# A change to a kernel

A Trainium2 kernel in raw Bass. Each change is traced through the code before it is run; then its result is given, and at the end why.

## The inputs

From the reference program:

~~~python
D_MODEL = 1024
BATCH = 1
SEQ = 256
DEPTH = 2
N_A_LAYERS = DEPTH // 2
N_B_LAYERS = DEPTH - N_A_LAYERS
MIX_W = D_MODEL
MEM_LEN = 256
MEM_HEADS = 4
MEM_HEAD_DIM = 64
MEM_W = MEM_HEADS * MEM_HEAD_DIM
SEQ_MIX_W = MIX_W - MEM_W
HGRN_EXPAND = 128
HGRN_HEADS = SEQ_MIX_W // HGRN_EXPAND
HGRN_DK = HGRN_EXPAND
HGRN_DV = SEQ_MIX_W // HGRN_HEADS
HGRN_CHUNK = 64
SB_HEAD_DIM = 64
SB_HEADS = SEQ_MIX_W // SB_HEAD_DIM
SB_BLOCK = 128
A_IN_W = 4 * SEQ_MIX_W + MEM_W
B_IN_W = SEQ_MIX_W + MEM_W
N_GROUPS = 4
EXPERTS_PER_GROUP = 4
N_EXPERTS = N_GROUPS * EXPERTS_PER_GROUP
TOP_K_IN_GROUP = 2
D_EXPERT = 256
DEEPNORM_ALPHA = (2 * DEPTH) ** 0.25
DEEPNORM_BETA = (8 * DEPTH) ** -0.25
LN_EPS = 1e-5
RMS_EPS = 1e-6
DEPTH_2 = 1
N_MIXERS = 2
N_ATTN_LAYERS = (DEPTH_2 + N_MIXERS - 1) // N_MIXERS
N_SSM_LAYERS = DEPTH_2 // N_MIXERS
ATTN_HEAD_DIM = 64
ATTN_HEADS = D_MODEL // ATTN_HEAD_DIM
Q_BLOCK = 128
SSM_EXPAND = 2
SSM_D_INNER = SSM_EXPAND * D_MODEL
SSM_HEAD_DIM = 64
def setup_inputs(seed=0):
    out = dict(first_inputs(seed))
    for name, value in second_inputs(seed + 1).items():
        if name != "x":
            out[name + "_2"] = value
    return out
def setup_inputs(seed=0):
    import zlib
    import numpy as np
    out = dict(_drawn_inputs(seed))
    spreads = {}
    factors = {'mem': 3.185,
     'a_gnorm': 8.0,
     'w_mem_kv': 3.141,
     'b_group': 8.0,
     'b_router': 8.0,
     'ln_mix_b_2': 2.844,
     'ffn_conv_b_2': 8.0,
     'ln_ffn_b_2': 2.956,
     'ple_b_gate_2': 24.108}
    for name, (base, spread) in spreads.items():
        noise = np.random.default_rng([zlib.crc32(name.encode()), seed]).standard_normal(out[name].shape)
        drawn = base * np.exp(spread * noise) if base else spread * noise
        out[name] = __import__('jax').numpy.asarray(drawn.astype(out[name].dtype))
    for name, factor in factors.items():
        out[name] = (out[name] * factor).astype(out[name].dtype)
    return out
~~~

## The kernel

This version passes the check below. Parts that the changes do not touch are left out, as marked.

~~~python
import math
from contextlib import ExitStack
import concourse.bass as bass
from concourse import mybir
F32 = mybir.dt.float32
F32R = mybir.dt.float32r
I32 = mybir.dt.int32
I8 = mybir.dt.int8
ALU = mybir.AluOpType
ACT = mybir.ActivationFunctionType
AX = mybir.AxisListType.X
P = 128
D = 1024
T = 256
TB = T // P
KC = D // P
SEQ_W = 768
# ... lines 18 to 36 left out
HALF = 2048
RING = 4
# ... lines 39 to 51 left out
SLABS = 3 * RING
# ... lines 53 to 66 left out
def kept_at(layer, s):
# ... lines 68 to 70 left out
    j, part = divmod(s - RING, 2)
    return ("hi", "lo")[part], (base + j) % RING
def landed_at(layer, n):
    turn, s = divmod(n, SLABS)
# ... lines 75 to 92 left out
O_ROWS = {1: ((0, 1, 6, 7), (2, 3, 4, 5)), 2: ((0, 1, 2, 3), (4, 5, 6, 7))}
UNITS = {}
_order = []
def _unit(name, h, n, banks, who):
    UNITS[name] = (h, n, banks, who)
# ... lines 98 to 129 left out
    last = {}
# ... lines 131 to 134 left out
class Tally:
    def __init__(self, eng, sem):
        self.eng, self.sem, self.n, self.dyn = eng, sem, 0, None
# ... lines 138 to 141 left out
    def settle(self, but=0):
        n = self.n - but
        self.eng.wait_ge(self.sem, n if self.dyn is None else self.dyn + n)
# ... lines 145 to 152 left out
def build(nc, a, out, FAST_LIMIT=SLOTS):
    ctx = ExitStack()
    with ctx:
# ... lines 156 to 162 left out
        def sem(name):
            if name not in sems:
                sems[name] = ctx.enter_context(nc.semaphore(name))
            return sems[name]
        raw = sb("raw", [P, RING, HALF])
        w_hi = sb("w_hi", [P, RING, HALF], F32R)
        w_lo = sb("w_lo", [P, RING, HALF], F32R)
        x_res = sb("x_res", [P, TB, D])
        xt = sb("xt", [P, 2, KC, T], F32R)
        xt_hi, xt_lo = xt[:, 0, :, :], xt[:, 1, :, :]
        mixed = sb("mixed", [P, TB, D])
        gain = sb("gain", [P, 2, D])
        mt_hi = sb("mt_hi", [P, KC, T], F32R)
        mt_lo = sb("mt_lo", [P, KC, T], F32R)
# ... lines 177 to 187 left out
        before = sb("before", [P, P])
# ... lines 189 to 224 left out
        psum = ctx.enter_context(nc.psum_tensor("psum", [P, 8, 512], F32))
# ... lines 226 to 239 left out
        r_beta = ar(8192, 2, KC, 20)
        r_part = ar(8512, 2, 4, 20)
        x_hi, x_lo = (t[:].rearrange("p (b k) t -> p b (k t)", b=TB) for t in (xt_hi, xt_lo))
        xt_raw = ar(0, KC, T)
        bias_sb, bias_fox = ar(1536, P), ar(1664, P)
        logits_t = ar(8192, T)
        pl_bias = ar(7680, D)
# ... lines 247 to 254 stand in the diff
        lo_split = sem("lo_split")
        half_used = sem("half_used")
        drained_a, drained_v = sem("drained_a"), sem("drained_v")
        tr_done, tr_hi, tr_lo = sem("tr_done"), sem("tr_hi"), sem("tr_lo")
# ... lines 259 to 261 left out
        def w_half(h, part):
            return part[:, h % RING, :]
        slab_in = [sem(f"slab_in{i}") for i in range(SLABS - RING)]
        slab_used = sem("slab_used")
        def slab(layer, n):
            part, slot = kept_at(layer, n % SLABS)
            return {"raw": raw, "hi": hi_as_raw, "lo": lo_as_raw}[part][:, slot, :]
        def slab_sem(layer, n):
            part, slot = kept_at(layer, n % SLABS)
# ... lines 271 to 277 left out
        def _(sp):
            def send(slot, dst_src):
                for dst, src in dst_src:
                    sp.dma_start(dst, src).then_inc(raw_in[slot], 16)
            def fm(w, col):
                v = w.rearrange("(k p) n -> p k n", p=P)[:, :, col:col + 256]
                return lambda r: [(r.rearrange("p (k n) -> p k n", k=8)[:, 4 * i:4 * i + 4, :],
                                   v[:, 4 * i:4 * i + 4, :]) for i in range(2)]
# ... lines 286 to 297 left out
            def put(make):
                nonlocal h
                if h >= RING:
                    sp.wait_ge(lo_split, h - RING + 1)
                if slab_freed("raw", h):
                    sp.wait_ge(slab_used, slab_freed("raw", h))
                if h - RING in NATIVE:
                    sp.wait_ge(sem("native_used"), NATIVE.index(h - RING) + 1)
                send(h % RING, make(raw[:, h % RING, :]))
                h += 1
            def experts(layer):
# ... lines 309 to 312 left out
                for n, (kind, e, half) in enumerate(STREAM):
                    s = n % SLABS
                    if layer == 0 and n == SLABS - 2:
                        sp.wait_ge(sem("counted"), 2)
                    if n >= SLABS:
                        sp.wait_ge(slab_used, len(STREAM) * layer + both(n - SLABS))
                    elif s < RING:
                        sp.wait_ge(lo_split, base - RING + s + 1)
                    else:
                        sp.wait_ge(half_used, base - RING + (s - RING) // 2 + 1)
                    r, landed = slab(layer, n), slab_sem(layer, n)
                    if kind == "G":
                        for i in range(2):
                            cs = slice(HALF // 2 * i, HALF // 2 * i + HALF // 2)
                            sp.dma_start(r[:, cs], gate_up[e, half, :, cs]).then_inc(landed, 16)
                    else:
                        v = r.rearrange("p (k n) -> p k n", k=2)
                        for i in range(2):
                            sp.dma_start(v[:, i, :], wd[e, :, i, :]).then_inc(landed, 16)
            def gains(g, b, n):
                if n:
                    sp.wait_ge(ln_done, 4 * n)
                for i, v in enumerate((g, b)):
# ... lines 336 to 352 stand in the diff
                for half in range(2):
                    put(tm(wa, 2 * SEQ_W + 512 * j, half))
            put(fm(wa, 4 * SEQ_W))
            for half in range(2):
                put(fm(a["w_mem_kv"][0], MEM_W * half))
            put(fm(a["w_mem_kv"][1], MEM_W))
            for layer in range(2):
                if layer:
# ... lines 361 to 368 left out
                    for half in range(2):
                        for j in range(2):
                            put(tm_rows(a["w_o"][1], 512 * j, O_ROWS[1][half]))
                else:
                    for half in range(2):
                        for j in range(2):
                            put(tm(a["w_o"][0], 512 * j, half))
                    put(fm(a["w_mem_kv"][1], 0))
# ... lines 377 to 383 stand in the diff
                    put(tm(wc, 2 * D + 512 * j, half))
            for j in range(4):
                put(fm(wc, 256 * j))
                put(fm(wc, D + 256 * j))
            for half in range(2):
                for j in range(2):
                    put(tm(a["attn_w_out_2"][0], 512 * j, half))
            put(rows(a["ple_w_proj_2"][0], 0))
# ... lines 392 to 398 stand in the diff
                put(fm(wu2, 256 * j))
            for j in range(FC // 2):
                put(rows(a["ffn_w_down_2"][0], 2 * j))
            gains(a["ln_ffn_g_2"][0], a["ln_ffn_b_2"][0], 5)
            for j in range(2):
                for half in range(2):
                    put(tm(a["ple_w_gate_2"][0], 512 * j, half))
            assert h == HALVES
            out_v = out[0].rearrange("(b p) d -> p b d", p=P)
            for n, (b, at, width) in enumerate(GATE_TILES):
                sp.wait_ge(sem("result"), n + 1)
                cs = slice(at, at + width)
                sp.dma_start(out_v[:, b, cs], x_res[:, b, cs]).then_inc(out_in, 16)
            sp.wait_ge(out_in, 16 * len(GATE_TILES))
# ... lines 413 to 424 left out
        def _(pool):
# ... lines 426 to 455 left out
            pool.nop().then_inc(consts, 1)
# ... lines 457 to 469 left out
            pool.nop().then_inc(consts, 1)
            pool.wait_ge(small_in, 96)
# ... lines 472 to 480 left out
            pool.nop().then_inc(sem("r_sums_in"), 1)
# ... lines 482 to 528 left out
        ends = {UNITS[u][0] + UNITS[u][1] - 1: u for u in _order}
# ... lines 530 to 564 left out
        def _(pe):
            def mm(o, l, r, start, stop, skip=False):
                return pe.matmul(o, l, r, start=start, stop=stop, skip_group_check=skip)
            def free(name):
                for u in free_waits(name):
                    for who, s in (("a", drained_a), ("v", drained_v)):
                        if who in UNITS[u][3]:
                            pe.wait_ge(s, drained_by(u, who))
            def passes(hi, lo, whi, wlo):
# ... lines 574 to 595 stand in the diff
                                  n == 2 * KC - 1 and i == 2, skip=True)
# ... lines 597 to 602 stand in the diff
                    tm256_block(name, b, xh, xl, after)
            def tm256_block(name, b, xh, xl, after=nothing, ks=range(KC)):
                h, _, banks, _ = UNITS[name]
                pe.wait_ge(lo_split, h + 1)
                wh, wl = (w_half(h, w).rearrange("p (k n) -> p k n", k=8) for w in (w_hi, w_lo))
                for k in ks:
                    ts = slice(P * b, P * b + P)
                    for i, (x, w) in enumerate(passes(xh[:, k, ts], xl[:, k, ts], wh[:, k, :], wl[:, k, :])):
                        last = mm(psum[:, banks[0], 256 * b:256 * b + 256], x, w,
                                  b == 0 and k == 0 and i == 0, b == 1 and k == KC - 1 and i == 2, skip=True)
                    if (b, k) == (1, KC - 1):
                        last.then_inc(half_used, 1)
                    after((KC * b + k + 1) / (2 * KC))
            def tm_half(h, half, banks, xh, xl, after=nothing):
                pe.wait_ge(lo_split, h + 1)
                wh, wl = (w_half(h, w).rearrange("p (k n) -> p k n", k=4) for w in (w_hi, w_lo))
                for b in range(TB):
                    for kk in range(4):
# ... lines 621 to 624 left out
                        if (b, kk) == (1, 3):
                            last.then_inc(half_used, 1)
                        after((4 * b + kk + 1) / 8)
            def tm_block(h, half, b, bank, xh, xl, fresh=True):
                pe.wait_ge(lo_split, h + 1)
                wh, wl = (w_half(h, w).rearrange("p (k n) -> p k n", k=4) for w in (w_hi, w_lo))
                ts = slice(P * b, P * b + P)
                for kk in range(4):
                    k = 4 * half + kk
                    for i, (x, w) in enumerate(passes(xh[:, k, ts], xl[:, k, ts], wh[:, kk, :], wl[:, kk, :])):
                        last = mm(psum[:, bank, :], x, w, fresh and k == 0 and i == 0, k == KC - 1 and i == 2,
                                  skip=True)
                if b:
                    last.then_inc(half_used, 1)
# ... lines 639 to 641 left out
            def mark(banks):
                for bank in banks:
                    mm(psum[:, bank, :], zeros_r[:], zeros_r[:].rearrange("p (o n) -> p o n", o=1)
                       .to_broadcast([P, 4, P]), True, True, skip=True).then_inc(sem("marked"), 1)
            def turn(s, src, chunk0, n=4):
                if s >= 2:
                    pe.wait_ge(tr_lo, s - 1)
                bank = 4 + 2 * (s % 2)
                for c in range(n):
                    for b in range(TB):
                        k = chunk0 + c
                        last = pe.transpose(psum[:, bank + c // 2, T * (c % 2) + P * b:T * (c % 2) + P * b + P],
                                            src[:, b, P * k:P * k + P], ident[:])
                last.then_inc(tr_done, 1)
            def turn_block(s, n, b):
                pe.wait_ge(tr_lo, s)
# ... lines 658 to 663 left out
            def turn_part(s, n, b, c):
                pe.wait_ge(tr_lo, s)
# ... lines 666 to 669 left out
            def native_block(h, half, bank, after=nothing):
                pe.wait_ge(raw_in[h % RING], 32 * fills(h))
                pe.wait_ge(sem("plain_in"), NATIVE.index(h) + 1)
                w = raw[:, h % RING, :].rearrange("p (k n) -> p k n", k=4)
                for kk in range(4):
                    last = mm(psum[:, bank, :], x_plain[:, 4 * half + kk, :], w[:, kk, :], half == 0 and kk == 0,
                              half == 1 and kk == 3, skip=True)
                    if kk == 3:
                        last.then_inc(sem("native_used"), 1)
                    after(kk)
            def keep_busy(n, bank):
                for _ in range(n):
                    mm(psum[:, bank, :], zeros_r[:], zeros_r[:].rearrange("p (o n) -> p o n", o=1)
                       .to_broadcast([P, 4, P]), True, True)
# ... lines 684 to 690 stand in the diff
                                            p_in_t[:, b, P * c:P * c + P], ident[:])
                last.then_inc(tr_done, 1)
            pe.wait_ge(consts, 1)
            keep_busy(9, 4)
            pe.wait_ge(consts, 2)
            pe.wait_ge(sem("x_in0"), 16)
# ... lines 697 to 707 stand in the diff
                fm_half(f"A_F{j}", xt_hi, xt_lo)
            pe.wait_ge(tr_lo, 4)
            def a_step(st):
                p, i = divmod(st, STEPS)
                if i <= len(LEVELS):
                    pe.wait_ge(sem("x_ready"), decayed(st))
                else:
                    pe.wait_ge(drained_a, drained_by(f"A_Q{p}", "a"))
# ... lines 716 to 733 left out
            for n, h in enumerate(A_HALVES):
                name = next(u for u in _order if UNITS[u][0] <= h < UNITS[u][0] + UNITS[u][1])
                due = [3 * n]
                def step_after(share):
                    while due[0] < min(3 * n + int(3 * share + 1e-6), N_STEPS):
                        a_step(due[0])
                        due[0] += 1
                if name.startswith("A_IG"):
                    if h == UNITS[name][0]:
# ... lines 743 to 751 stand in the diff
                rows = slice(64 * (h % 2), 64 * (h % 2) + 64)
                for b in range(TB):
                    last = mm(psum[:, bank, T * b:T * b + T], qm[rows, h // 2, P * b:P * b + P],
                              mem_k[rows, layer, h // 2, :], True, True)
# ... lines 756 to 778 left out
            for p in range(3):
                for hh in range(2):
                    h = 2 * p + hh
                    cs = slice(P * h, P * h + P)
# ... lines 783 to 818 left out
            def project_chunks(layer, ks, b, js=(0, 1)):
                at, chunks = (0, B_CHUNK) if layer == 1 else (8, list(range(KC)))
                order = O_ROWS[layer][0] + O_ROWS[layer][1]
                for j in js:
                    for k in ks:
# ... lines 824 to 826 left out
                        pe.wait_ge(lo_split, h + 1)
# ... lines 828 to 830 left out
                        wh, wl = (w_half(h, w).rearrange("p (k n) -> p k n", k=4)[:, kk, :] for w in (w_hi, w_lo))
# ... lines 832 to 834 left out
                        if b and kk == 3:
                            last.then_inc(half_used, 1)
# ... lines 837 to 869 left out
            def experts(layer):
# ... lines 871 to 881 left out
                def between(share):
                    if share == 1 / 16:
                        turn_raw(0, 1)
                    if share == 3 / 16:
                        raw_logits(0, 1)
                    if share == 9 / 16:
# ... lines 888 to 894 stand in the diff
                    raw_logits(1, 1)
                    keep_busy(8, 7)
                    count_chosen()
                    keep_busy(5, 7)
# ... lines 899 to 935 left out
                def scatter(p, blocks=range(TB)):
                    for c in range(2):
                        for y, ready in zip(y_of(p), ("y_hi", "y_lo")):
                            pe.wait_ge(s[ready], 2 * p + c + 1)
                            for b in blocks:
                                scatter_block(p, c, y, b)
                def part(p, c, b):
                    for y, ready in zip(y_of(p), ("y_hi", "y_lo")):
                        pe.wait_ge(s[ready], 2 * p + c + 1)
# ... lines 945 to 947 left out
                def close_sums():
                    for c in range(2):
                        part(PAIRS - 2, c, 0)
                    for c in range(2):
                        part(PAIRS - 1, c, 0).then_inc(sem("moe_done"), 1)
# ... lines 953 to 958 left out
                    for c in range(2):
                        part(PAIRS - 3, c, 1).then_inc(sem("moe_done"), 1)
# ... lines 961 to 1009 left out
                def hooks(p):
                    g = p // 2
                    def after(k):
                        if k != 2:
                            return
                        if p == 0 and layer == 0:
                            pe.wait_ge(drained_a, drained_by("MK1", "a"))
                        if p == 1:
                            pe.wait_ge(s["perm_out"], 1)
                        if p % 2 == 0:
                            gates_of(g)
                        turn_perm(p)
                        if p == 1:
                            pe.wait_ge(h_ready, pair_of(layer, 1))
                        if p < 2:
                            gather_two(p)
                        else:
                            scatter(p - 2, range(TB) if p - 2 < PAIRS - HELD else range(1))
                        if p:
                            pe.wait_ge(s["gates_out"], g + 1)
                            pe.wait_ge(s["perm_out"], p + 1)
                            turn_h(p - 1)
                        if p > 1 and g < GROUPS - 1:
                            gather_two(p)
# ... lines 1034 to 1160 left out
            def middle(u):
# ... lines 1162 to 1167 left out
                for hh in range(2):
                    o, sp = psum[:, slot(u) + hh, :], b_s[:, p % 2, hh, :]
# ... lines 1170 to 1185 left out
            def weighted_values(u, p, w):
                for n, cols, out_cols in ((0, slice(0, T), slice(0, T)), (1, slice(T, 384), slice(P, T))):
                    for hh in range(2):
                        cs = slice(64 * (2 * p + hh), 64 * (2 * p + hh) + 64)
# ... lines 1190 to 1228 left out
            def turn_sums(share):
                if share != 0.5:
                    return
                pe.wait_ge(sem("c_out"), 1)
# ... lines 1233 to 1239 stand in the diff
                if p % 2 == 0:
                    pe.wait_ge(drained_a, drained_by(f"C_Q{p // 2}", "a"))
                    pe.wait_ge(drained_v, drained_by(f"C_K{p // 2}", "v"))
                if p >= 3:
                    pe.wait_ge(sem("unit_taken"), 8 + p - 2)
                o = [psum[:, slot(p) + hh, :] for hh in range(2)]
                rows = [slice(64 * hh, 64 * hh + 64) for hh in range(2)]
# ... lines 1247 to 1250 left out
                for hh in range(2):
                    h = 2 * p + hh
                    mm(o[hh][:, 0:384], c_pick[:, h:h + 1].to_broadcast([P, P]), c_rows,
                       False, False, skip=True)
# ... lines 1255 to 1285 left out
            def row_block(h, b, xh, xl, bank, first, last_one, after=nothing):
                pe.wait_ge(lo_split, h + 1)
                wh, wl = (w_half(h, w).rearrange("p (k n) -> p k n", k=2) for w in (w_hi, w_lo))
# ... lines 1289 to 1299 left out
                if b:
                    last.then_inc(half_used, 1)
# ... lines 1302 to 1322 left out
            def up_pair(j, h, i=None):
                for q in range(2):
                    pe.wait_ge(lo_split, h + q + 1 if i is None else i * 4 + (h + q + 1))
                    wh, wl = (w_half(h + q, w).rearrange("p (k n) -> p k n", k=8) for w in (w_hi, w_lo))
# ... lines 1327 to 1333 left out
                    last.then_inc(half_used, 1)
# ... lines 1335 to 1347 left out
            def gate_tile(n, after=nothing):
# ... lines 1349 to 1351 left out
                for k in range(KC):
                    h = AT["PG"] + 2 * (at // 512) + k // 4
                    if k % 4 == 0:
                        split_ready(SETS["L5"] + 2 * b + k // 4)
                        pe.wait_ge(lo_split, h + 1)
                    ws = slice(at % 512, at % 512 + width)
                    wh, wl = (w_half(h, w).rearrange("p (k n) -> p k n", k=4)[:, k % 4, ws] for w in (w_hi, w_lo))
                    for i, (x, w) in enumerate(passes(xt_hi[:, k, ts], xt_lo[:, k, ts], wh, wl)):
                        last = mm(o, x, w, k == 0 and i == 0 and n < len(GATE_TILES) - 1, k == KC - 1 and i == 2,
                                  skip=True)
                    after(k)
                last.then_inc(sem("gate_done"), 1)
            def turn_second(k):
# ... lines 1365 to 1371 stand in the diff
            keep_busy(1, 4)
            gate_tile(0)
            gate_tile(1, turn_second)
            for n in range(2, len(GATE_TILES)):
                gate_tile(n)
        @block.scalar
        def _(act):
            own = Tally(act, sem("act_own"))
            done = [0]
            def fn(o, i, f, **kw):
                return act.activation(o, i, f, **kw)
            limit = [AT["E0"]]
            def round_to(upto):
                while done[0] < min(upto, limit[0]):
                    h = done[0]
                    act.wait_ge(raw_in[h % RING], 32 * fills(h))
                    if h >= RING:
                        act.wait_ge(half_used, h - RING + 1)
                    if slab_freed("hi", h):
                        act.wait_ge(slab_used, slab_freed("hi", h))
                    fn(w_half(h, w_hi), w_half(h, raw), ACT.Copy).then_inc(hi_split, 1)
                    done[0] += 1
            def used(h):
                round_to(h + 1 + AHEAD)
                act.wait_ge(half_used, h + 1)
            def split_set(s):
                act.wait_ge(tr_done, s + 1)
                dst, c0 = (mt_hi, 4 * (s - 2)) if s in (2, 3) else (xt_hi, 4 * (s % 2))
                fn(dst[:, c0:c0 + 4, :].rearrange("p k t -> p (k t)"),
                   psum[:, 4 + 2 * (s % 2):6 + 2 * (s % 2), :].rearrange("p b n -> p (b n)"), ACT.Copy)\
                    .then_inc(tr_hi, 1)
            def split_block(s, b):
                for c in range(2):
                    act.wait_ge(tr_done, s + 2 * b + c + 1)
                    fn(of_block(xt_hi, b)[:, c, :, :], turned(b)[:, c, :, :], ACT.Copy).then_inc(tr_hi, 1)
            def copy_unit(name, dst, bank, scale=1.0, f=ACT.Copy):
                used(UNITS[name][0] + UNITS[name][1] - 1)
                fn(dst, psum[:, bank, 0:dst.free_size()], f, scale=scale).then_inc(drained_a, 1)
            def set_sum(b, j, alpha):
# ... lines 1411 to 1423 stand in the diff
                .then_inc(small_in, 16)
# ... lines 1425 to 1432 stand in the diff
                copy_unit(f"A_Q{j}", pair(hq, j), UNITS[f"A_Q{j}"][2][0], f=ACT.Silu)
            act.preload_act_table_set("natural_log_exp_and_others")
            split_set(2)
            split_set(3)
            act.wait_ge(small_in, 96)
            for v, w in small_parts(0):
                last = fn(v, w, ACT.Copy)
# ... lines 1440 to 1488 left out
            for n, h in enumerate(A_HALVES):
                for st in range(max(3, 3 * n), min(3 * n + 3, N_STEPS)):
                    a_exp(st)
                if h - 1 in ends and h > A_HALVES[0]:
                    a_drain(ends[h - 1])
# ... lines 1494 to 1519 left out
            def experts(layer):
# ... lines 1521 to 1532 left out
                def round_x(b):
                    act.wait_ge(ln_done, 8 * layer + 2 * b + 2)
                    act.wait_ge(half_used, AT[f"O{layer}"] + 4)
                    fn(x_hi[:, b, :], x_res[:, b, :], ACT.Copy).then_inc(sem("x_rounded"), 1)
# ... lines 1537 to 1650 left out
            def first(u):
# ... lines 1652 to 1761 left out
            def ff_pair(j, i=None):
# ... lines 1763 to 1767 left out
                else:
                    hh = h + 3
                    act.wait_ge(raw_in[hh % RING], at(32 * fills(hh), 32))
                    act.wait_ge(half_used, at(hh - RING + 1, 4))
                    fn(w_half(hh, w_hi), w_half(hh, raw), ACT.Copy).then_inc(hi_split, 1)
                    act.wait_ge(half_used, at(h + 1, 4))
# ... lines 1774 to 1787 left out
                else:
                    hh = h + 4
                    act.wait_ge(raw_in[hh % RING], at(32 * fills(hh), 32))
                    act.wait_ge(half_used, at(hh - RING + 1, 4))
                    fn(w_half(hh, w_hi), w_half(hh, raw), ACT.Copy).then_inc(hi_split, 1)
                act.wait_ge(sem("ff_conv"), at(j + 1, 2))
                fn(ff_g[:, j % 2, :], ff_t[:, j % 2, :], ACT.Gelu).then_inc(sem("ff_gelu"), 1)
                act.wait_ge(half_used, at(h + 2, 4))
# ... lines 1796 to 1802 left out
            def row_round(j):
                if j >= 4:
                    act.wait_ge(half_used, AT["DN"] + j - 3)
                q = 2 * (j % 4)
                fn(mt_hi[:, q:q + 2, :].rearrange("p k t -> p (k t)"), ff_a[:, 2 * j:2 * j + 2, :]
                   .rearrange("p k t -> p (k t)"), ACT.Copy).then_inc(sem("fa_hi"), 1)
# ... lines 1809 to 1833 left out
        def _(dve):
            own = Tally(dve, sem("dve_own"))
            done = [0]
            def split_half(h, up):
                dve.wait_ge(hi_split, up)
                return dve.tensor_tensor(w_half(h, w_lo), w_half(h, raw), w_half(h, w_hi).bitcast(F32),
                                         ALU.subtract).then_inc(lo_split, 1)
            limit = [AT["E0"]]
            def split_to(upto):
                while done[0] < min(upto, limit[0]):
                    h = done[0]
                    if h >= RING:
                        dve.wait_ge(half_used, h - RING + 1)
                    if slab_freed("lo", h):
                        dve.wait_ge(slab_used, slab_freed("lo", h))
                    split_half(h, h + 1)
                    done[0] += 1
            def used(h, ahead=AHEAD):
                split_to(h + 1 + ahead)
                dve.wait_ge(half_used, h + 1)
            def rest(o, whole, hi):
                return dve.tensor_tensor(o, whole, hi.bitcast(F32), ALU.subtract)
            def split_set(s):
                dve.wait_ge(tr_hi, s + 1)
                if s in (2, 3):
                    hi, lo, c0 = mt_hi, mt_lo, 4 * (s - 2)
                else:
                    hi, lo, c0 = xt_hi, xt_lo, 4 * (s % 2)
                flat = "p k t -> p (k t)"
                rest(lo[:, c0:c0 + 4, :].rearrange(flat),
                     psum[:, 4 + 2 * (s % 2):6 + 2 * (s % 2), :].rearrange("p b n -> p (b n)"),
                     hi[:, c0:c0 + 4, :].rearrange(flat)).then_inc(tr_lo, 1)
            def split_block(s, b):
                for c in range(2):
                    dve.wait_ge(tr_hi, s + 2 * b + c + 1)
                    rest(of_block(xt_lo, b)[:, c, :, :], turned(b)[:, c, :, :], of_block(xt_hi, b)[:, c, :, :])\
                        .then_inc(tr_lo, 1)
            def copy_unit(name, dst, bank, scale=None, ahead=AHEAD):
                used(UNITS[name][0] + UNITS[name][1] - 1, ahead)
                src = psum[:, bank, 0:dst.free_size()]
                if scale is None:
# ... lines 1875 to 1877 left out
                ins.then_inc(drained_v, 1)
            def pair(v, p):
                return v[:, 2 * p:2 * p + 2, :].rearrange("p h t -> p (h t)")
            dve.wait_ge(consts, 3)
# ... lines 1882 to 1895 stand in the diff
            dve.tensor_scalar(c_pick[:], c_pick[:].bitcast(F32), -1.0, None, ALU.mult)\
                .then_inc(sem("pick_ready"), 1)
            split_to(AT["A_F"] + 3)
            split_set(2)
            split_set(3)
            dve.wait_ge(small_h, 1)
            for (lo, whole), (hi, _) in zip(small_parts(1), small_parts(0)):
                last = rest(lo, whole, hi)
            last.then_inc(small_l, 1)
            def forget(j):
                if j:
                    dve.wait_ge(sem("g_ready"), j)
                dve.wait_ge(half_used, AT["A_F"] + j + 1)
# ... lines 1909 to 1947 left out
            def a_scale(st):
# ... lines 1949 to 1953 left out
                dve.wait_ge(drained_a, drained_by(f"A_Q{p}", "a"))
# ... lines 1955 to 1997 left out
            for n, h in enumerate(A_HALVES):
                for st in range(3 * n, min(3 * n + 3, N_STEPS)):
                    if 3 <= st + 1 < N_STEPS and st != 3:
                        a_logs(st + 1)
                    if st >= 4:
                        a_scale(st)
                    if st:
# ... lines 2005 to 2011 stand in the diff
                if n == 0:
                    a_logs(4)
                    a_scale(3)
                if h < A_HALVES[-1]:
                    split_to(h + AHEAD)
# ... lines 2017 to 2062 left out
            def norm(n, eps, ready, then, between=0, upto=0, scaled=0):
                first = 3 + 2 * n
# ... lines 2065 to 2074 left out
                def shift(b):
                    dve.wait_ge(rstd_ready, first + b + 1)
                    for c in range(2):
                        cs = slice(512 * c, 512 * c + 512)
# ... lines 2079 to 2081 left out
                for b in range(TB):
# ... lines 2083 to 2089 left out
                    dve.wait_ge(gain_in, 32 * (n + 1))
# ... lines 2091 to 2100 left out
            def expert_norm(n, ready, s, base):
                first = 3 + 2 * n
                for b in range(TB):
# ... lines 2104 to 2110 left out
                    dve.wait_ge(gain_in, 32 * (n + 1))
# ... lines 2112 to 2115 left out
                    dve.wait_ge(rstd_ready, first + b + 1)
# ... lines 2117 to 2130 left out
            def projected(layer):
                def ready(b, c=0):
# ... lines 2133 to 2148 left out
            def mix_norm(layer):
                n, ready = 2 * layer, projected(layer)
# ... lines 2151 to 2163 left out
                def shift(b):
                    dve.wait_ge(rstd_ready, 3 + 2 * n + b + 1)
                    for c in range(2):
                        cs = slice(512 * c, 512 * c + 512)
# ... lines 2168 to 2378 left out
            rest(c_rows[32:48, P:384], psum[32:48, 6, 0:T], c_rows[32:48, P:384]).then_inc(sem("c_split"), 1)
            dve.wait_ge(tr_hi, SETS["p"] + 1)
            rest(ht_lo[:, 0, :, :].rearrange("p k t -> p (k t)"), psum[:, 7, :],
                 ht_hi[:, 0, :, :].rearrange("p k t -> p (k t)")).then_inc(tr_lo, 1)
# ... lines 2383 to 2415 left out
            dve.nop().then_inc(sem("ff_free"), 2)
            norm(4, LN_EPS, projected(2), then=SETS["L4"])
            split_to(AT["UP"] + 3)
            def ff_pair(j, i=None):
# ... lines 2420 to 2427 left out
                else:
                    hh = h + 3
                    dve.wait_ge(half_used, at(hh - RING + 1, 4))
# ... lines 2431 to 2446 left out
                if i is None:
                    split_to(h + 2 + AHEAD)
                    dve.wait_ge(half_used, h + 2)
                else:
                    hh = h + 4
                    dve.wait_ge(half_used, at(hh - RING + 1, 4))
                    split_half(hh, at(hh + 1, 4))
                    dve.wait_ge(half_used, at(h + 2, 4))
# ... lines 2455 to 2469 left out
            def row_rest(j):
                dve.wait_ge(sem("fa_hi"), j + 1)
                q = 2 * (j % 4)
                rest(mt_lo[:, q:q + 2, :].rearrange("p k t -> p (k t)"),
                     ff_a[:, 2 * j:2 * j + 2, :].rearrange("p k t -> p (k t)"),
                     mt_hi[:, q:q + 2, :].rearrange("p k t -> p (k t)")).then_inc(sem("fa_lo"), 1)
# ... lines 2476 to 2479 left out
            for j in range(FC // 2):
                split_to(min(AT["DN"] + j + 4, AT["PG"] + 2))
                if j + 4 < FC // 2:
                    row_rest(j + 4)
            def downed(b, c):
                if b == 0:
                    dve.wait_ge(sem("down_b0"), 1)
# ... lines 2487 to 2493 stand in the diff
                dve.wait_ge(sem("gate_done"), n + 1)
                dve.tensor_tensor(pl_s[:, 2 * b + at // 512, cs], psum[:, GATE_BANK[n], 0:width],
                                  pl_bias[:, at:at + width], ALU.add).then_inc(sem("pl_sum"), 1)
            def gate_out(n):
                b, at, width = GATE_TILES[n]
                cs = slice(at, at + width)
# ... lines 2500 to 2502 left out
                dve.tensor_tensor(x_res[:, b, cs], x_res[:, b, cs], s, ALU.add).then_inc(sem("result"), 1)
# ... lines 2504 to 2542 left out
~~~

## The check

Each version is built for the chip and then run in the instruction-level simulator with its race detector on. The run must end, and the outputs must be finite and agree with the reference within bounds. A version can fail by a data race, a semaphore race, a deadlock, NaN or inf, wrong values, a read of memory that it has not written, or a refusal by the build. The simulator fills memory that was never written with NaN and refuses most reads of bytes that still belong to an earlier tile.

## Change 1, to the kernel above

~~~diff
--- before.py
+++ after.py
@@ -247,8 +247,8 @@
         p_in_t = ar(8704, TB, 256)
         pp = [mem_k[:].rearrange("p l c t -> p (l c t)"), mem_v[:].rearrange("p l m c -> p (l m c)")]
         raw_in = [sem(f"raw_in{i}") for i in range(RING)]
-        mem_in, small_in, gain_in = sem("mem_in"), sem("small_in"), sem("gain_in")
-        p_in, gnorm_in, c_moved, out_in = sem("p_in"), sem("gnorm_in"), sem("c_moved"), sem("out_in")
+        side_in, small_in, gain_in = sem("side_in"), sem("small_in"), sem("gain_in")
+        rows_in, out_in = sem("rows_in"), sem("out_in")
         consts = sem("consts")
         consts_r = sem("consts_r")
         hi_split = sem("hi_split")
@@ -336,17 +336,17 @@
                     sp.dma_start(gain[:, i, :], v.rearrange("(o d) -> o d", o=1).to_broadcast([P, D]))\
                         .then_inc(gain_in, 16)
             wa = a["a_w_in"][0]
-            first = fm(wa, 0)(raw[:, 0, :])
-            for c in range(2):
-                cs = slice(512 * c, 512 * c + 512)
-                sp.dma_start(x_res[:, :, cs], a["x"][0].rearrange("(b p) d -> p b d", p=P)[:, :, cs])\
-                    .then_inc(sem(f"x_in{c}"), 16)
-                sp.dma_start(*first[c]).then_inc(raw_in[0] if c else sem("first_in"), 16)
-            sp.nop().then_inc(raw_in[0], 16)
-            h = 1
-            for j in range(1, 3):
-                put(fm(wa, 256 * j))
-            sp.dma_start(mixed[:], a["mem"][0].rearrange("(b p) d -> p b d", p=P)).then_inc(mem_in, 16)
+            for j in range(3):
+                first = fm(wa, 256 * j)(raw[:, j, :])
+                for c in range(2):
+                    if j == 0:
+                        cs = slice(512 * c, 512 * c + 512)
+                        sp.dma_start(x_res[:, :, cs], a["x"][0].rearrange("(b p) d -> p b d", p=P)[:, :, cs])\
+                            .then_inc(sem(f"x_in{c}"), 16)
+                    sp.dma_start(*first[c]).then_inc(raw_in[j] if c else sem(f"first_in{j}"), 16)
+                sp.nop().then_inc(raw_in[j], 16)
+            h = 3
+            sp.dma_start(mixed[:], a["mem"][0].rearrange("(b p) d -> p b d", p=P)).then_inc(side_in, 16)
             for j in range(3):
                 put(fm(wa, SEQ_W + 256 * j))
             for j in range(3):
@@ -377,7 +377,7 @@
                     sp.wait_ge(sem("mixed_ready"), 4)
                 gains(a["ln_mix_g"][layer], a["ln_mix_b"][layer], 2 * layer)
                 experts(layer)
-            sp.dma_start(p_in_t, a["p_2"][0, 0].rearrange("(b p) d -> p b d", p=P)).then_inc(p_in, 16)
+            sp.dma_start(p_in_t, a["p_2"][0, 0].rearrange("(b p) d -> p b d", p=P)).then_inc(side_in, 16)
             wc = a["attn_w_in_2"][0]
             for j in range(2):
                 for half in range(2):
@@ -392,7 +392,7 @@
             gains(a["ln_mix_g_2"][0], a["ln_mix_b_2"][0], 4)
             sp.wait_ge(sem("logits"), 1)
             sp.dma_start(pl_bias, a["ple_b_gate_2"][0].rearrange("(o d) -> o d", o=1).to_broadcast([P, D]))\
-                .then_inc(sem("pl_bias_in"), 16)
+                .then_inc(rows_in, 16)
             wu2 = a["ffn_w_up_2"][0]
             for j in range(FC // 2):
                 put(fm(wu2, FFN + 256 * j))
@@ -574,22 +574,15 @@
                 return ((hi, whi), (hi, wlo), (lo, whi))
             def nothing(share):
                 pass
-            def fm_half(name, xh, xl, s=None, after=nothing):
+            def fm_half(name, xh, xl, after=nothing):
                 h, _, banks, _ = UNITS[name]
                 free(name)
                 if h:
                     pe.wait_ge(lo_split, h + 1)
-                fm_products(h, banks[0], xh, xl, s, after)
-            def fm_products(h, bank, xh, xl, s=None, after=nothing):
+                fm_products(h, banks[0], xh, xl, after)
+            def fm_products(h, bank, xh, xl, after=nothing):
                 wh, wl = (w_half(h, w).rearrange("p (k n) -> p k n", k=8) for w in (w_hi, w_lo))
-                order = [(c, k) for c in range(2) for k in range(KC)]
-                if s is not None:
-                    order.sort(key=lambda v: v[1] // 4)
-                for n, (c, k) in enumerate(order):
-                    if s is not None and c == 0 and k % 4 == 0:
-                        if h == 0:
-                            pe.wait_ge(*((sem("first_lo"), 1) if k == 0 else (lo_split, 1)))
-                        split_ready(s + k // 4)
+                for n, (c, k) in enumerate([(c, k) for c in range(2) for k in range(KC)]):
                     ws = slice(P * c, P * c + P)
                     for i, (x, w) in enumerate(passes(xh[:, k, :], xl[:, k, :], wh[:, k, ws], wl[:, k, ws])):
                         last = mm(psum[:, bank, T * c:T * c + T], w, x, n == 0 and i == 0,
@@ -597,6 +590,25 @@
                     if n == 2 * KC - 1:
                         last.then_inc(half_used, 1)
                     after((n + 1) / (2 * KC))
+            def first_half(name, after=nothing):
+                h, _, (bank,), _ = UNITS[name]
+                free(name)
+                wh, wl = (w_half(h, w).rearrange("p (k n) -> p k n", k=8) for w in (w_hi, w_lo))
+                for part in range(2):
+                    for x, ready, w, (split, n) in (
+                            (xt_hi, tr_hi, wh, (hi_split if part else sem("first_hi"), h + 1)),
+                            (xt_lo, tr_lo, wh, (hi_split if part else sem("first_hi"), h + 1)),
+                            (xt_hi, tr_lo, wl, (lo_split if part else sem("first_lo"), h + 1))):
+                        pe.wait_ge(split, n)
+                        pe.wait_ge(ready, part + 1)
+                        for c in range(2):
+                            for k in range(4 * part, 4 * part + 4):
+                                begins = part == 0 and w is wh and x is xt_hi and (c, k) == (0, 0)
+                                ends = part == 1 and w is wl and (c, k) == (1, KC - 1)
+                                last = mm(psum[:, bank, T * c:T * c + T], w[:, k, P * c:P * c + P], x[:, k, :],
+                                          begins, ends, skip=True)
+                            after(part, w is wh and x is xt_hi, c)
+                last.then_inc(half_used, 1)
             def tm256(name, xh, xl, after=nothing):
                 free(name)
                 for b in range(TB):
@@ -684,7 +696,7 @@
             def split_ready(s):
                 pe.wait_ge(tr_lo, s + 1)
             def turn_p():
-                pe.wait_ge(p_in, 16)
+                pe.wait_ge(side_in, 32)
                 for c in range(2):
                     for b in range(TB):
                         last = pe.transpose(psum[:, 7, T * c + P * b:T * c + P * b + P],
@@ -697,11 +709,15 @@
             turn(0, x_res, 0)
             keep_busy(3, 0)
             pe.wait_ge(consts, 3)
-            pe.wait_ge(sem("x_in1"), 16)
-            turn(1, x_res, 4)
+            def turn_rest(part, first, c):
+                if (part, first, c) == (0, True, 0):
+                    pe.wait_ge(sem("x_in1"), 16)
+                    turn(1, x_res, 4)
+            def go_on(part, first, c):
+                pass
             for j in range(3):
-                fm_half(f"A_Q{j}", xt_hi, xt_lo, 0)
-            pe.wait_ge(mem_in, 16)
+                first_half(f"A_Q{j}", go_on if j else turn_rest)
+            pe.wait_ge(side_in, 16)
             turn(2, mixed, 0)
             turn(3, mixed, 4)
             for j in range(3):
@@ -743,9 +759,9 @@
                         free(name)
                     tm_half(h, h - UNITS[name][0], UNITS[name][2], xt_hi, xt_lo, step_after)
                 elif name == "A_QM":
-                    fm_half(name, xt_hi, xt_lo, None, step_after)
+                    fm_half(name, xt_hi, xt_lo, step_after)
                 elif name == "MK0":
-                    fm_half(name, mt_hi, mt_lo, None, step_after)
+                    fm_half(name, mt_hi, mt_lo, step_after)
                 else:
                     tm256(name, mt_hi, mt_lo, step_after)
             def mem_scores(layer, qm, h, bank):
@@ -888,7 +904,7 @@
                         count_chosen()
                 raw_logits(layer, 0)
                 if layer == 0:
-                    fm_half("MK1", mt_hi, mt_lo, None, between)
+                    fm_half("MK1", mt_hi, mt_lo, between)
                 else:
                     turn_raw(1, 1)
                     keep_busy(3, 7)
@@ -1233,7 +1249,7 @@
                 for b in range(TB):
                     last = pe.transpose(psum[:, 6, P * b:P * b + P], c_c[:, b, :], ident[:])
                 last.then_inc(sem("c_turned"), 1)
-            fm_half("C_K0", xt_hi, xt_lo, None, turn_sums)
+            fm_half("C_K0", xt_hi, xt_lo, turn_sums)
             pe.wait_ge(sem("c_split"), 2)
             pe.wait_ge(sem("pick_ready"), 1)
             def fox_scores(p):
@@ -1365,7 +1381,7 @@
                 if k == 5:
                     turn_block(SETS["L5"], 5, 1)
             pe.wait_ge(sem("pp_out"), 2)
-            pe.wait_ge(sem("pl_bias_in"), 16)
+            pe.wait_ge(rows_in, 32)
             keep_busy(3, 4)
             turn_block(SETS["L5"], 5, 0)
             mm(psum[:, GATE_BANK[-1], 0:LAST_WIDTH], ones[0:1, :], pl_bias[0:1, D - LAST_WIDTH:D], True, False, skip=True)
@@ -1411,13 +1427,16 @@
                 fn(psum[:, 2 * b + j, :], x_res[:, b, 512 * j:512 * j + 512], ACT.Copy, scale=alpha)\
                     .then_inc(sem("sums_set"), 1)
             act.preload_act_table_set("silu_and_others")
-            split_set(0)
-            act.wait_ge(sem("first_in"), 16)
-            fn(w_hi[:, 0, 0:HALF // 2], raw[:, 0, 0:HALF // 2], ACT.Copy).then_inc(sem("first_hi"), 1)
-            split_set(1)
-            act.wait_ge(raw_in[0], 32)
-            fn(w_hi[:, 0, HALF // 2:], raw[:, 0, HALF // 2:], ACT.Copy).then_inc(hi_split, 1)
-            done[0] = 1
+            for h in range(3):
+                if h == 0:
+                    split_set(0)
+                act.wait_ge(sem(f"first_in{h}"), 16)
+                fn(w_hi[:, h, 0:HALF // 2], raw[:, h, 0:HALF // 2], ACT.Copy).then_inc(sem("first_hi"), 1)
+                if h == 0:
+                    split_set(1)
+                act.wait_ge(raw_in[h], 32)
+                fn(w_hi[:, h, HALF // 2:], raw[:, h, HALF // 2:], ACT.Copy).then_inc(hi_split, 1)
+            done[0] = 3
             act.dma_start(small_w[:, 0:2, :], a["r_weights"]).then_inc(small_in, 16)
             act.dma_start(small_w[:, 2, 0:128], a["f_weights"]).then_inc(small_in, 16)
             act.dma_start(r_bias[:], a["r_bias"].rearrange("(o l) e -> o l e", o=1).to_broadcast([P, 2, 20]))\
@@ -1425,8 +1444,7 @@
             act.dma_start(f_bias[:], a["attn_b_f_2"].to_broadcast([P, 16])).then_inc(small_in, 16)
             act.dma_start(conv[:], a["conv"]).then_inc(small_in, 16)
             act.dma_start(ln_fm[:], a["ln_fm"]).then_inc(small_in, 16)
-            act.dma_start(gain[:, 0, 0:SEQ_W], a["a_gnorm"].to_broadcast([P, SEQ_W])).then_inc(gnorm_in, 16)
-            round_to(3)
+            act.dma_start(gain[:, 0, 0:SEQ_W], a["a_gnorm"].to_broadcast([P, SEQ_W])).then_inc(rows_in, 16)
             def pair(v, p):
                 return v[:, 2 * p:2 * p + 2, :].rearrange("p h t -> p (h t)")
             for j in range(3):
@@ -1882,14 +1900,17 @@
             dve.tensor_copy(ident_r[:], ident[:])
             dve.tensor_copy(bias_sb_r[:], bias_sb[:])
             dve.tensor_copy(bias_fox_r[:], bias_fox[:]).then_inc(consts_r, 1)
-            split_set(0)
-            dve.wait_ge(sem("first_hi"), 1)
-            rest(w_lo[:, 0, 0:HALF // 2], raw[:, 0, 0:HALF // 2], w_hi[:, 0, 0:HALF // 2]).then_inc(sem("first_lo"), 1)
-            split_set(1)
-            dve.wait_ge(hi_split, 1)
-            rest(w_lo[:, 0, HALF // 2:], raw[:, 0, HALF // 2:], w_hi[:, 0, HALF // 2:]).then_inc(lo_split, 1)
-            done[0] = 1
-            split_to(3)
+            for h in range(3):
+                if h == 0:
+                    split_set(0)
+                dve.wait_ge(sem("first_hi"), h + 1)
+                rest(w_lo[:, h, 0:HALF // 2], raw[:, h, 0:HALF // 2], w_hi[:, h, 0:HALF // 2])\
+                    .then_inc(sem("first_lo"), 1)
+                if h == 0:
+                    split_set(1)
+                dve.wait_ge(hi_split, h + 1)
+                rest(w_lo[:, h, HALF // 2:], raw[:, h, HALF // 2:], w_hi[:, h, HALF // 2:]).then_inc(lo_split, 1)
+            done[0] = 3
             dve.tensor_tensor(f_both[0:32, :], ident[0:32, 0:16], ident[0:32, 16:32], ALU.add)\
                 .then_inc(sem("both_ready"), 1)
             own.link(dve.tensor_tensor(c_pick[:], ident[:, 0:16], ident[:, 32:48], ALU.add))
@@ -2005,7 +2026,7 @@
                         a_merge(st - 1)
                 if 3 * n < N_STEPS <= 3 * n + 3:
                     dve.wait_ge(drained_a, drained_by("A_IG2", "a"))
-                    dve.wait_ge(gnorm_in, 16)
+                    dve.wait_ge(rows_in, 16)
                     dve.tensor_tensor(hg[:], hg[:], gain[:, 0, 0:SEQ_W].rearrange("p (o n) -> p o n", o=1)
                                       .to_broadcast([P, TB, SEQ_W]), ALU.mult).then_inc(sem("gate_ready"), 1)
                     a_merge(N_STEPS - 1)
@@ -2487,7 +2508,7 @@
                 else:
                     dve.wait_ge(half_used, AT["DN"] + FC // 2)
             norm(5, LN_EPS, downed, then=SETS["L5"], between=AT["PG"] + 3, scaled=HALVES)
-            dve.wait_ge(sem("pl_bias_in"), 16)
+            dve.wait_ge(rows_in, 32)
             def gate_sum(n):
                 b, at, width = GATE_TILES[n]
                 cs = slice(at % 512, at % 512 + width)
~~~

### Trace

1. Hunks in order.
   - Names: `mem_in`, `p_in`, `gnorm_in` and `c_moved` go; `side_in` and `rows_in` arrive.
   - SP start: halves 0 to 2 are each sent as two pieces on `first_in{j}` and `raw_in[j]`, plus a nop of 16; `h = 3`. The `mem` and `p_2` loads count on `side_in`, `pl_bias` on `rows_in`.
   - PE: `fm_half` and `fm_products` lose `s`. New `first_half` reads `xt_hi`, `xt_lo` and slots 0..2 of `w_hi`, `w_lo`, and waits on `first_hi`, `first_lo`, `hi_split`, `lo_split`, `tr_hi`, `tr_lo`. `turn(1, ...)` moves into a hook. `turn_p`, the `mem` wait and the bias wait take the new names.
   - ACT and DVE: a loop over three halves in two pieces each, `done[0] = 3`. The gnorm load and its wait, and the DVE bias wait, use `rows_in`.

2. SP loop. For j=0, c=0: x columns 0..511 go to `x_in0`, then weights k 0..3 to `first_in0`. For c=1: x columns 512..1023 go to `x_in1`, k 4..7 to `raw_in[0]`. For j=1 and 2 only weights are sent. Each `raw_in[j]` gets 16 from a DMA and 16 from the nop, total 32. Can ACT's wait for 32 pass before the DMA lands? The nop alone gives 16, and the Trainium skill's DMA page says that only the full 16 of a DMA means its data landed; 32 needs both. The first piece is not covered by that count, but ACT waits for `first_in{h}` at 16 before reading it. The column split fits: view "p (k n)" with k=8 and n=256 puts k 0..3 in columns 0..1023, which is `HALF // 2`.

3. Ring continuity. The next `put` has h=3, slot 3, with `h >= RING` false. Then h=4 waits `lo_split` at 1 and refills slot 0; its two DMAs bring `raw_in[0]` to 64. For slot 1, h=5 waits `lo_split` at 2, an increment on the second DVE subtract of half 1, behind the first subtract on the same in-order engine and behind ACT's `hi_split` at 2. That is the arrangement slot 0 had already, and the reads are finished on both engines.

4. Could the new ACT, DVE and PE orders form a cycle? PE does `turn(0)`, giving `tr_done` 1. ACT `split_set(0)` gives `tr_hi` 1, then `first_in0`, `first_hi` 1, then it waits `tr_done` 2. PE in `first_half("A_Q0")`, part 0, first product, waits `first_hi` 1 and `tr_hi` 1, both already supplied. It runs c=0, k 0..3, then the hook waits `x_in1` and runs `turn(1)`, giving `tr_done` 2. Nothing between needs `hi_split` or `tr_hi` 2. ACT then proceeds to `tr_hi` 2 and `hi_split` 1. DVE: `tr_lo` 1, `first_hi` 1, `first_lo` 1, `tr_hi` 2, `tr_lo` 2, `hi_split` 1, `lo_split` 1. PE's second product waits `tr_lo` 1, its third `first_lo` 1, then part 1 waits `hi_split` 1, `tr_hi` 2, `tr_lo` 2, `lo_split` 1. All are supplied, so no cycle.

5. Middle and last trips, j=1 and 2. ACT needs `first_in1`, then `raw_in[1]` at 32; it gives `first_hi` 2 and `hi_split` 2, then 3 and 3. DVE follows with `first_lo` and `lo_split` 2, 3. PE waits h+1 each time: 2, 3. `tr_hi` at 1 or 2 is long met. With `done[0] = 3` the next `round_to` and `split_to` take half 3 with `hi_split` and `lo_split` 4, so counts stay continuous. ACT's small-load DMAs now follow these splits; none of the steps that ACT passes first depends on `small_in`.

6. PSUM group. `begins` is true once: part 0, `wh`, `xt_hi`, (0,0). It clears the bank's bits, per the PSUM page of the Trainium skill, so c=1's first product, sent later without the flag, overwrites, and everything else adds. The three zero matmuls of `keep_busy(3, 0)` leave bits that this clears. `ends` is true on the very last matmul: part 1, `wl`, c=1, k=7. Per region there are 8 k values times three products: hi·hi, lo·hi, hi·lo, the same sum as `passes`. `w is wh` and `x is xt_hi` compare the same objects placed in the tuple, so the tests work.

7. Bank conflicts from the earlier start. The old code waited `tr_lo` before the first A_Q0 matmul; the new one waits only `tr_hi` 1, so DVE may still be reading banks 4 and 5. Could A_Q0 use one of them? The bank table is left out, but `turn(2)` writes banks 4 and 5 after the A_Q units, waiting only for `tr_lo` 1 and no drain, and `turn(3)` uses 6 and 7 likewise. In passing code the A_Q banks must therefore lie elsewhere. `turn(1)` now interleaves with an open group, but in banks 6 and 7, which nobody reads until `tr_done` 2. ACT writes `xt_hi` chunks 4..7 while PE reads 0..3: disjoint.

8. Weight reuse. `half_used` rises once per half on the last matmul, and the tensor page says matmuls complete in program order. ACT for h=4 waits `half_used` 1: all six product passes over slot 0 are done.

9. Merged semaphores. `side_in`: can the `p_2` load meet PE's wait for 16? SP issues it after both `experts` calls and `mixed_ready` at 4, behind weight slots that PE had to release long after that wait. Then `turn_p` waits 32, both loads. `rows_in`: gnorm from ACT gives 16. DVE's wait for 16 lies in layer A; SP adds the other 16 only after `logits` at 1, in the later fox layer, and after ring slots that DVE had split since. Waits for 32 on PE and DVE need both. Two issuing queues share one semaphore here; their increments are separated by that chain, and the count is full at each wait.

10. Names and callers. Printed calls that passed `None` are all amended. `c_moved` has no printed use; left-out lines could hold one, or an old-name wait, but nothing printed shows it. Semaphore names go from six removed to five added, so that budget does not grow. Operands keep their dtypes: F32R weights and activations, with `rest` bitcasting the hi part.

11. Weighing: the riskiest new access is the first product of A_Q0, reading `xt_hi` chunks 0..3 and `w_hi` columns 0..1023 before the lo halves exist. It is closed by `pe.wait_ge(split, n)` on `first_hi` and `pe.wait_ge(ready, part + 1)` on `tr_hi`. The remaining doubt is over left-out uses of removed names and the shared DMA semaphore. The forecast is a pass.

Verdict before the run: it passes the check (chance of passing: 85 in 100).

### Result

The version passed the check. It also gave the right result on a Trainium2 chip.

## Why change 1 passed

A near version failed with a semaphore race:

~~~text
SemaphoreRace: Activation (I-6905) waits for semaphore $136 first_in >= 16, which can be met by SP (I-68) (incremented it to 16) and also by SP (I-75) (incremented it to 48): on hardware the wait may pass after either.
~~~

From that version to this one (the hunks that bear on the fault; 9 others are left out):

~~~diff
--- before.py
+++ after.py
@@ -344,8 +344,8 @@
                         sp.dma_start(x_res[:, :, cs], a["x"][0].rearrange("(b p) d -> p b d", p=P)[:, :, cs])\
                             .then_inc(sem(f"x_in{c}"), 16)
-                    sp.dma_start(*first[c]).then_inc(raw_in[j] if c else sem("first_in"), 16)
+                    sp.dma_start(*first[c]).then_inc(raw_in[j] if c else sem(f"first_in{j}"), 16)
                 sp.nop().then_inc(raw_in[j], 16)
             h = 3
-            sp.dma_start(mixed[:], a["mem"][0].rearrange("(b p) d -> p b d", p=P)).then_inc(mem_in, 16)
+            sp.dma_start(mixed[:], a["mem"][0].rearrange("(b p) d -> p b d", p=P)).then_inc(side_in, 16)
             for j in range(3):
                 put(fm(wa, SEQ_W + 256 * j))
@@ -1431,5 +1431,5 @@
                 if h == 0:
                     split_set(0)
-                act.wait_ge(sem("first_in"), 16 * (h + 1))
+                act.wait_ge(sem(f"first_in{h}"), 16)
                 fn(w_hi[:, h, 0:HALF // 2], raw[:, h, 0:HALF // 2], ACT.Copy).then_inc(sem("first_hi"), 1)
                 if h == 0:
~~~

The easiest place to break was the first piece of each weight half. Three such DMAs are now in flight at once, because SP issues them with no wait between. `.then_inc(raw_in[j] if c else sem(f"first_in{j}"), 16)` gives each its own semaphore, and ACT waits `act.wait_ge(sem(f"first_in{h}"), 16)`, so only the DMA of that half can meet the wait.

The near version put all three on `first_in` and waited for `16 * (h + 1)`. Its message says that the wait for 16 can be met by SP (I-68) and also by SP (I-75), the increment counted to 48, likely the piece of half 2. The rule is in the message and in the Trainium skill's DMA page: DMAs in flight that share a semaphore can fill each other's count, since the engines finish independently.

The merged `side_in` and `rows_in` share a semaphore too, but their DMAs are not in flight together. The `p_2` load follows weight refills that need PE's progress past `side_in` 16. The `pl_bias` load follows `sem("logits")` and later refills, after DVE's wait for `rows_in` 16. `first_half` waits for each operand's own split before reading it.

The trace in hindsight. The forecast was right. Step 2 touched the deciding line, but only for whether 16 means landed; it never asked whether another first piece could meet the wait, the risk that the near version shows. Step 9 rightly closed the merged names.

Step 10 counts "six removed to five added". Removed are `mem_in`, `p_in`, `gnorm_in`, `c_moved`, `pl_bias_in` and `first_in`, six; added are `side_in`, `rows_in`, `first_in0`, `first_in1`, `first_in2`, five. That count holds.

Step 7 inferred the A_Q banks without the left-out unit lines, and step 10 rested on left-out uses of old names; the pass settles both for the simulator. The chip run gave the right result.

To carry over. When a change puts several DMAs in flight where one was before, check for each intermediate wait that every increment of its semaphore that it does not count is ordered after the wait or after the increments that it counts; a semaphore for each DMA ensures this. When it merges semaphores, check that the earlier wait has passed, or the increments that it counts have arrived, before the next DMA is issued.
